# A change to a kernel

A Trainium2 kernel in Tile. Each change is traced through the code before it is run; then its result is given, and at the end why.

## The inputs

From the reference program:

~~~python
D_MODEL = 1024
BATCH = 1
SEQ = 512
DEPTH = 2
HEAD_DIM = 64
N_A_LAYERS = DEPTH // 2
N_B_LAYERS = DEPTH - N_A_LAYERS
MEM_LEN = 256
MEM_HEADS = 4
MEM_W = MEM_HEADS * HEAD_DIM
RWKV_HEADS = (D_MODEL - MEM_W) // HEAD_DIM
RWKV_W = RWKV_HEADS * HEAD_DIM
DECAY_LORA = 64
AAA_LORA = 64
GATE_LORA = 128
RWKV_SHIFT_W = 3 * RWKV_W + DECAY_LORA + AAA_LORA + GATE_LORA
A_IN_W = RWKV_SHIFT_W + MEM_W
DIL_GROUPS = ((128, 1), (512, 4), (2048, 16))
DIL_GROUP_HEADS = 4
DIL_HEADS = len(DIL_GROUPS) * DIL_GROUP_HEADS
DIL_W = DIL_HEADS * HEAD_DIM
DIL_OUT_W = DIL_GROUP_HEADS * HEAD_DIM
BLOCK = 128
NUM_BUCKETS = 32
MAX_DISTANCE = 2048
D_FF = 2816
NORM_EPS = 1e-6
LNX_EPS = 64e-5
NEG_INF = -1e30
kernel_name = 'yoco_rwkv7_dilated_macaron_hybrid'
~~~

The reference program's inputs, by name, type and shape:

~~~text
x: float32 [1, 512, 1024]
mem: float32 [1, 256, 1024]
ffn_pre_norm: float32 [2, 1024]
ffn_pre_w_in: float32 [2, 1024, 5632]
ffn_pre_w_out: float32 [2, 2816, 1024]
mix_norm: float32 [2, 1024]
ffn_post_norm: float32 [2, 1024]
ffn_post_w_in: float32 [2, 1024, 5632]
ffn_post_w_out: float32 [2, 2816, 1024]
mem_norm: float32 [2, 1024]
mem_w_kv: float32 [2, 1024, 512]
mem_q_norm: float32 [2, 64]
mem_k_norm: float32 [2, 64]
a_w_in: float32 [1, 1024, 2816]
a_shift_mu: float32 [1, 2560]
a_w0: float32 [1, 768]
a_w_up: float32 [1, 64, 768]
a_a0: float32 [1, 768]
a_a_up: float32 [1, 64, 768]
a_g_up: float32 [1, 128, 768]
a_kk_scale: float32 [1, 768]
a_k_a: float32 [1, 768]
a_r_k: float32 [1, 12, 64]
a_lnx_g: float32 [1, 768]
a_lnx_b: float32 [1, 768]
a_w_out: float32 [1, 1024, 1024]
b_w_q: float32 [1, 1024, 1024]
b_q_norm: float32 [1, 64]
b_w_out: float32 [1, 512, 1024]
kv_norm: float32 [1024]
kv_w: float32 [1024, 1536]
kv_k_norm: float32 [64]
rel_bias: float32 [32, 12]
~~~

## The kernel

This version passes the check below. Parts that the changes do not touch are left out, as marked.

~~~python
# ... lines 1 to 5 stand in the diff
from concourse import mybir
from concourse._compat import with_exitstack
F32 = mybir.dt.float32
F32R = mybir.dt.float32r
AF = mybir.ActivationFunctionType
ALU = mybir.AluOpType
AX = mybir.AxisListType
PSUM = bass.MemoryType.PSUM
P = 128
T = 512
D = 1024
KD = D // P
FF = 2816
NF = FF // P
HD = 64
NPAIR = 6
MEM = 256
C = 64
WB = 4
NCH = T // C
# ... lines 26 to 30 left out
LEVELS = (2, 4, 8, 16, 32)
def t5_buckets(dist):
    dist = np.maximum(np.asarray(dist), 0)
    large = 16 + (
        np.log(np.maximum(dist, 1).astype(np.float32) / np.float32(16.0))
        / np.float32(math.log(128.0))
        * np.float32(16.0)
    ).astype(np.int32)
    return np.where(dist < 16, dist, np.minimum(large, 31))
def constants():
# ... lines 41 to 56 stand in the diff
    for v in range(9):
        if v < 7:
            dist = (3 - v) + DIL * diff
            ok = (dist >= 0) & (dist <= 128)
        elif v == 7:
            dist, ok = DIL * diff, diff >= 0
        else:
            dist, ok = DIL * diff, (diff >= 0) & (diff % 4 == 0)
# ... lines 65 to 71 stand in the diff
    return np.ascontiguousarray(w.reshape(k // P, P, f // P, P).transpose(2, 1, 0, 3))
def swapped(n):
    return np.arange(n).reshape(-1, 2, HD)[:, ::-1].reshape(-1)
def pack(x, mem, ffn_pre_norm, ffn_pre_w_in, ffn_pre_w_out, mix_norm, ffn_post_norm, ffn_post_w_in,
         ffn_post_w_out, mem_norm, mem_w_kv, mem_q_norm, mem_k_norm, a_w_in, a_shift_mu, a_w0, a_w_up,
         a_a0, a_a_up, a_g_up, a_kk_scale, a_k_a, a_r_k, a_lnx_g, a_lnx_b, a_w_out, b_w_q, b_q_norm,
         b_w_out, kv_norm, kv_w, kv_k_norm, rel_bias):
    a = {}
# ... lines 80 to 82 left out
    order = np.concatenate([np.arange(2304, 2560)] + [
        np.concatenate([768 + j * P + np.arange(P), j * P + np.arange(P), 1536 + sw[j * P:(j + 1) * P]])
        for j in range(NPAIR)] + [np.arange(2560, 2816)])
# ... lines 86 to 92 left out
    a["wa_out"] = tiles_of(a_w_out[0][np.concatenate([sw, np.arange(768, 1024)])])
    a["wb_q"] = tiles_of(b_w_q[0])
    a["wb_out"] = tiles_of(b_w_out[0][np.r_[256:512, 0:256]])
    a["w_kv"] = tiles_of(kv_w)
    a["lo_up"] = np.concatenate([a_w_up[0], a_a_up[0]], 0)
    a["g_up"] = a_g_up[0][:, sw]
    a["rel"] = rel_bias
    vec = []
    def col(v):
        vec.append(np.asarray(v).reshape(-1, P))
        return sum(x.shape[0] for x in vec) - vec[-1].shape[0]
    at = {}
    for l in range(2):
        at[f"g{l}0"], at[f"g{l}m"], at[f"g{l}1"] = col(ffn_pre_norm[l]), col(mix_norm[l]), col(ffn_post_norm[l])
        at[f"gmem{l}"] = col(mem_norm[l])
        at[f"mq{l}"], at[f"mk{l}"] = col(np.tile(mem_q_norm[l], 2)), col(np.tile(mem_k_norm[l], 2))
    at["gkv"] = col(kv_norm)
    at["kvk"], at["bq"] = col(np.tile(kv_k_norm, 2)), col(np.tile(b_q_norm[0], 2))
    at["mu"] = col(a_shift_mu[0][order[:2560]])
    at["w0"], at["a0"], at["kks"], at["ka"] = col(a_w0[0]), col(a_a0[0]), col(a_kk_scale[0]), col(a_k_a[0])
    at["rk"] = col(a_r_k[0].reshape(-1))
    at["lg"], at["lb"] = col(a_lnx_g[0][sw]), col(a_lnx_b[0][sw])
    a["vec"] = np.concatenate(vec, 0).T
    a["cst"], a["hot"], a["neg"] = constants()
    return {k: np.ascontiguousarray(v) for k, v in a.items()}, at
BANKS = {"mm": 2, "sc": 4, "py": 2}
def chunks(t):
    return t.rearrange("p (c u) -> p c u", u=C)
def blocks(t):
    return t.rearrange("p (b c) u -> p b c u", c=2)
# ... lines 123 to 129 stand in the diff
    def __init__(self, net, gain, square=True, n=T, pool=None, tags=("uh", "ul"), sums="vector", place=None, later=False):
        self.net, self.gain, self.square, self.n, self.place = net, gain, square, n, place
        self.pool, self.tags = pool or net.xp, tags
        self.parts, self.acc = [], None
        self.sums, self.later, self.left = getattr(net.nc, sums), later, []
    def add(self, x):
        net, nc, n = self.net, self.net.nc, self.n
        j = len(self.parts)
        if self.place:
            h, l = self.place(j)
        else:
            h, l = (self.pool.tile([P, n], F32R, tag=t, bufs=KD, name=net.nm(t)) for t in self.tags)
        net.split_into(h, l, x, net.v(self.gain, j))
        self.parts.append((h, l))
        if self.square:
            self.left.append(x)
            if not self.later:
                self.squares()
    def squares(self):
        net, nc = self.net, self.net.nc
        for x in self.left:
            sq = net.xp.tile([P, T], F32, tag="sq", bufs=3, name=net.nm("sq"))[:, :self.n]
            nc.scalar.activation(sq, x, AF.Square)
            if self.acc is not None:
                self.sums.tensor_tensor(sq, sq, self.acc, op=ALU.add)
            self.acc = sq
        self.left = []
    def rstd(self, ps):
        net, nc, n = self.net, self.net.nc, self.n
        nc.tensor.matmul(ps[:, :n], net.ones, self.acc, start=True, stop=True)
        r = net.xp.tile([P, T], F32, tag="rstd", bufs=2, name=net.nm("rstd"))[:, :n]
        nc.scalar.activation(r, ps[:, :n], AF.Sqrt, bias=net.eps, scale=1.0 / D)
        nc.vector.reciprocal(r, r)
        return r
WAIT, FREE = "wait", "free"
class Meter:
    def __init__(self):
        self.clock = dict(tensor=0.0, vector=0.0, scalar=0.0, gpsimd=0.0)
# ... lines 168 to 173 stand in the diff
            n *= s
        psum = ins[0].tensor.name in self.banks
        if engine == "tensor":
# ... lines 177 to 183 stand in the diff
            return 0.1 + n * (0.0022 if op.startswith("tensor_tensor") else 0.001)
        if op == "reciprocal":
            return 0.07 + n * 0.0063
        fast = op in ("tensor_scalar", "tensor_copy") and not psum
        return 0.07 + 0.06 * extra + n * (0.00052 if fast else 0.00104)
    def note(self, engine, op, args, kw):
        aps = [a for a in list(args) + list(kw.values()) if isinstance(a, bass.AP)]
        out, ins = aps[0], aps[1:]
# ... lines 192 to 195 left out
        end = start + self.cost(engine, op, out, ins, sum(a.shape[-1] == 1 for a in ins))
# ... lines 197 to 202 left out
    def follow(self, slots, n, tile):
        slots.append(tile.tensor.name)
# ... lines 205 to 207 left out
class Engine:
    def __init__(self, meter, name, real):
        self._meter, self._name, self._real = meter, name, real
# ... lines 211 to 218 left out
class Core:
    def __init__(self, nc):
        self.meter = Meter()
        self.sync = nc.sync
        for n in self.meter.clock:
            setattr(self, n, Engine(self.meter, n, getattr(nc, n)))
def weave(meter, strands):
    live = [[0.0, None, s] for s in strands]
    for x in live:
        x[0] = meter.clock["tensor"]
    while live:
        now = meter.clock["tensor"]
# ... lines 231 to 236 left out
        meter.end = max(now, cur[0])
# ... lines 238 to 244 left out
        elif said is WAIT:
            cur[0] = meter.end
def until(test):
    if not test():
        yield test
def run(gen):
    for _ in gen:
        pass
class Net:
    def __init__(self, tc, ctx, ap, at):
        self.tc, self.nc, self.ap, self.at = tc, Core(tc.nc), ap, at
        self.meter = self.nc.meter
        self.cp = ctx.enter_context(tc.tile_pool(name="const", bufs=1))
        self.wp = ctx.enter_context(tc.tile_pool(name="weights", bufs=2))
# ... lines 259 to 262 left out
    def nm(self, s):
        self.n += 1
        return f"{s}_{self.n}"
    def take(self, pool, shape, dtype, tag, bufs):
        t = pool.tile(shape, dtype, tag=tag, bufs=bufs, name=self.nm(tag))
        if pool.space == PSUM:
            self.meter.banks.add(t.tensor.name)
        self.meter.follow(self.slots.setdefault((id(pool), tag), []), bufs, t)
        return t
    def load_vectors(self):
        nc = self.nc
        self.vec = self.cp.tile(list(self.ap["vec"].shape), F32, name="vec")
        nc.sync.dma_start(self.vec, self.ap["vec"])
# ... lines 276 to 282 left out
    def load_constants(self):
        nc = self.nc
        width = self.ap["cst"].shape[1]
# ... lines 286 to 288 left out
        for n, w in zip(CONST_N, CONST_W):
            setattr(self, n, t[:, off:off + w])
            off += w
    def v(self, name, j=0):
        c = self.at[name] + j
        return self.vec[:, c:c + 1]
    def weight(self, src):
        nc = self.nc
        nb = src.shape[1]
# ... lines 298 to 302 left out
        lo = self.take(self.wp, [P, WB, P], F32R, "wlo", 4)[:, :nb]
        nc.scalar.activation(hi, raw, AF.Copy)
        self.split += 1
        eng = nc.vector if self.split % 2 and not self.busy_vector else nc.gpsimd
        eng.tensor_tensor(lo, raw, hi.bitcast(F32), op=ALU.subtract)
        return hi, lo
    busy_vector = False
    ready = ()
    def dense(self, jobs, mov, side=1):
        nk = jobs[0][1].shape[1]
        for c in range(0, nk, WB):
            for g in range(0, len(jobs), side):
                two = [(ps, *self.weight(src[:, c:min(c + WB, nk)])) for ps, src in jobs[g:g + side]]
                for k in range(c, min(c + WB, nk)):
                    xh, xl = mov[k]
                    first, last = k == 0, k == nk - 1
# ... lines 319 to 323 left out
    def split_into(self, hi, lo, src, gain=None):
# ... lines 325 to 331 left out
    def add_state(self, old, j, ps, nexts, dst, scale=None, permute=False, x=None):
# ... lines 333 to 345 left out
    def ffn(self, xin, which, u, nexts, dst, permute=False, before=(), within=None, after=None):
        nc, tc = self.nc, self.tc
        w1, w2 = self.ap[f"w1_{which}"], self.ap[f"w2_{which}"]
        with ExitStack() as ctx:
            hp = ctx.enter_context(tc.tile_pool(name=self.nm("ffn"), bufs=2, reuse_waits="tile"))
            pp = ctx.enter_context(tc.tile_pool(name=self.nm("ffnps"), bufs=8, space=PSUM, reuse_waits="tile"))
            def bank():
                return self.take(pp, [P, T], F32, "fps", 8)
            h = []
            lead = [(bank(), bank()) for _ in range(2)]
            run(self.dense([(b, w1[m + i * NF]) for m in range(2) for i, b in enumerate(lead[m])], u.parts, 2))
            r = u.rstd(bank())
            for m in range(NF):
# ... lines 359 to 370 left out
                gs = hp.tile([P, T], F32, tag="gs", name=self.nm("gs"))
                nc.vector.tensor_tensor(gs, g, r, op=ALU.mult)
                nc.scalar.activation(gs, gs, AF.Silu)
                hm = hp.tile([P, T], F32, tag="hm", name=self.nm("hm"))
                nc.vector.tensor_tensor(hm, up, gs, op=ALU.mult)
                hh = hp.tile([P, T], F32R, tag="hh", bufs=NF, name=self.nm("hh"))
                hl = hp.tile([P, T], F32R, tag="hl", bufs=NF, name=self.nm("hl"))
                self.split_into(hh, hl, hm)
                h.append((hh, hl))
            for j in range(KD):
                ps = bank()
                old = self.xp.tile([P, T], F32, tag="xin", bufs=2, name=self.nm("xin"))
# ... lines 383 to 388 left out
    def memory_operand(self, layer, tmp, bank, place, to):
        nc = self.nc
        u = Operand(self, f"gmem{layer}", n=MEM, place=place)
        for j in range(KD):
            x = tmp()
            nc.sync.dma_start(x, self.ap["memT"][:, j])
            u.add(x)
            yield WAIT
        to.append(u)
        for _ in range(8):
            yield FREE
        to.append(u.rstd(bank("sc")))
    def memory_kv(self, layer, tmp, bank, operand, out):
        nc = self.nc
        u, r, w = *operand, self.ap[f"wmem_{layer}"]
        kh, vt = out
        tiles = [bank("mm")[:, :MEM] for _ in range(4)]
        for j in (0, 2):
            yield from self.dense([(tiles[j], w[j]), (tiles[j + 1], w[j + 1])], u.parts)
        for j, ps in enumerate(tiles):
            t = tmp()
            nc.vector.tensor_tensor(t, ps, r, op=ALU.mult)
            if j < 2:
                yield from self.head_norm(kh[:, j], t, self.v(f"mk{layer}"), tmp, bank, MEM)
            else:
                yield WAIT
                tp = bank("sc")[:, :MEM]
                for b in range(2):
                    nc.tensor.transpose(tp[:, b * P:(b + 1) * P], t[:, b * P:(b + 1) * P], self.ident)
                nc.scalar.activation(vt[:, :, (j - 2) * P:(j - 1) * P], tp.rearrange("p (b u) -> p b u", u=P), AF.Copy)
                yield FREE
    def head_norm(self, out, t, gain, tmp, bank, n):
# ... lines 421 to 424 left out
        ps = bank("sc")[:, :n]
        nc.tensor.matmul(ps, self.same, sq, start=True, stop=True)
        nc.scalar.activation(sq, ps, AF.Sqrt, bias=self.eps, scale=1.0 / HD)
        yield WAIT
        yield from self.invert(sq)
        nc.vector.scalar_tensor_tensor(out, t, gain, sq, op0=ALU.mult, op1=ALU.mult)
        yield WAIT
    def invert(self, t):
        for c in range(0, t.shape[-1], P):
            self.nc.vector.reciprocal(t[:, c:c + P], t[:, c:c + P])
            yield WAIT
    def memory_attention(self, e, qn, kv, pool, bank, outs):
        nc = self.nc
        kh, vt = kv
        for j in range(2):
            yield from until(lambda: j in qn)
            rows = own(e)
            for h in range(2):
                lg = bank("sc", (P, 2, MEM))
                for i in range(2):
                    b = 2 * h + i
                    nc.tensor.matmul(lg[:, i], qn[j][rows, b * P:(b + 1) * P], kh[rows, j], start=True, stop=True,
                                     skip_group_check=True)
                mx = pool.tile([P, 2], F32, tag="mx", bufs=4, name=self.nm("mx"))
                sm = pool.tile([P, 2], F32, tag="sm", bufs=4, name=self.nm("sm"))
                nc.vector.tensor_reduce(mx, lg, axis=AX.X, op=ALU.max)
                nc.vector.tensor_scalar(mx, mx, -0.125, None, op0=ALU.mult)
                pr = self.big(*self.probs, (P, 2, MEM))
                for i in range(2):
                    nc.scalar.activation(pr[:, i], lg[:, i], AF.Exp, bias=mx[:, i:i + 1], scale=0.125,
# ... lines 455 to 457 left out
                for i in range(2):
                    nc.vector.tensor_scalar(pr[:, i], pr[:, i], sm[:, i:i + 1], None, op0=ALU.mult)
                yield WAIT
                pt = bank("sc", (P, 2, MEM))
                for k in range(2):
                    for i in range(2):
                        nc.tensor.transpose(pt[:, k, i * P:(i + 1) * P], pr[:, i, k * P:(k + 1) * P], self.ident)
                ptb = self.tmp().rearrange("p (k u) -> p k u", k=2)
                nc.scalar.activation(ptb, pt, AF.Copy)
                yield WAIT
                po = bank("sc")[:, :MEM]
                for k in range(2):
                    nc.tensor.matmul(po[rows], vt[:, k, j * P + e * HD:j * P + (e + 1) * HD], ptb[:, k],
                                     start=k == 0, stop=k == 1, skip_group_check=True)
                nc.scalar.activation(outs[j][rows, h * MEM:(h + 1) * MEM], po[rows], AF.Copy)
                yield FREE
    def mixer_a(self, xin, u, kv, mid, nexts, dst, after):
        nc, tc = self.nc, self.tc
        w = self.ap["wa_in"]
        with ExitStack() as ctx:
            pool = ctx.enter_context(tc.tile_pool(name="mixa", bufs=1, reuse_waits="tile"))
            pp = ctx.enter_context(tc.tile_pool(name="psa", bufs=2, space=PSUM, reuse_waits="tile"))
            def bank(tag, shape=(P, T)):
                return self.take(pp, list(shape), F32, tag, BANKS[tag])
            self.bank, self.pool, self.tmps, self.probs = bank, pool, 8, ("krv", 6)
# ... lines 483 to 496 stand in the diff
                if b is None:
                    nc.vector.tensor_scalar(t, src, m, None, op0=ALU.mult)
                else:
                    nc.vector.tensor_scalar(t, src, m, b, op0=ALU.mult, op1=ALU.add)
                return t
            self.cols = dict(hw0=derived("w0", 0.5), ha0=derived("a0", 0.5), nkks=derived("kks", -1.0),
                             hka=derived("ka", 0.5), oka=derived("ka", -0.5, 1.0))
            om = [self.big("y", 8) for _ in range(2)]
# ... lines 505 to 510 stand in the diff
            ys = []
            def shifted(ps, m, out):
                p = pool.tile([P, T + 1], F32, tag="pshift", bufs=2, name=self.nm("p"))
                nc.gpsimd.memset(p[:, 0:1], 0.0)
                nc.vector.tensor_tensor(p[:, 1:], ps, rr[0], op=ALU.mult)
                d = self.tmp()
                nc.gpsimd.tensor_tensor(d, p[:, :T], p[:, 1:], op=ALU.subtract)
                nc.vector.scalar_tensor_tensor(out, d, self.v("mu", m), p[:, 1:], op0=ALU.mult, op1=ALU.add)
            def projections():
                ps = [bank("mm"), bank("mm")]
                for i, step in enumerate(self.dense([(ps[0], w[0]), (ps[1], w[1])], u.parts, 2)):
                    if i == 4:
                        rr.append(u.rstd(bank("sc")))
                    yield step
                shifted(ps[0], 0, self.lo)
                nc.scalar.activation(self.lo[:HD], self.lo[:HD], AF.Tanh)
                shifted(ps[1], 1, self.gl)
                nc.scalar.activation(self.gl, self.gl, AF.Tanh, scale=0.5)
                nc.vector.tensor_scalar(self.gl, self.gl, 0.5, 0.5, op0=ALU.mult, op1=ALU.add)
                for j in range(NPAIR):
                    yield from until(lambda: j < 2 or self.made[j - 2])
                    self.lora[j] = pool.tile([P, 2, P], F32, tag="lora", bufs=3, name=self.nm("lora"))
                    nc.sync.dma_start(self.lora[j][:, 0], self.ap["lo_up"][:, j * P:(j + 1) * P])
                    nc.sync.dma_start(self.lora[j][:, 1], self.ap["g_up"][:, j * P:(j + 1) * P])
                    tiles = []
                    for i in range(3):
                        ps = bank("mm")
                        yield from self.dense([(ps, w[2 + 3 * j + i])], u.parts)
                        t = self.big("krv", 6)
                        shifted(ps, 2 + 3 * j + i, t)
                        tiles.append(t)
                    self.krv[j] = tiles
                for i in range(2):
                    ps = bank("mm")
                    yield from self.dense([(ps, w[20 + i])], u.parts)
                    nc.vector.tensor_tensor(om[i], ps, rr[0], op=ALU.mult)
                    q.append(om[i])
            qn = {}
            def memory(e):
                yield from until(lambda: len(q) > e)
                yield from self.head_norm(om[e], q[e], self.v("mq0"), self.tmp, bank, T)
                qn[e] = om[e]
                yield from until(lambda: self.made[NPAIR - 1])
                yield from self.memory_attention(e, qn, kv, pool, bank, om)
            def spare():
                return tuple(self.xp.tile([P, T], F32R, tag=t, bufs=KD, name=self.nm(t)) for t in ("uh", "ul"))
            def prepare():
# ... lines 558 to 567 stand in the diff
                    y = self.big("y", 8)
                    yield from self.rwkv_finish(j, y)
                    ys.append(y)
            def first_pass():
                yield from until(lambda: len(ys) >= NPAIR - 1)
                parts = [spare() for _ in ys[:NPAIR - 1]]
                for p, y in zip(parts, ys):
                    self.split_into(*p, y)
                    yield WAIT
                yield from self.project_out(xin, parts, 0, "wa_out", bank, [], mid)
            self.busy_vector = True
            weave(self.meter, [finish(), scan(0), scan(1), prepare(), memory(0), memory(1), projections(), first_pass()])
            pairs = [self.big("AR", 2, (P, 2, T), F32R) for _ in range(2)]
            parts = [(t[:, 0], t[:, 1]) for t in pairs] + [tuple(self.big("krv", 6, dtype=F32R) for _ in range(2))]
            for p, y in zip(parts, (ys[5], om[0], om[1])):
                self.split_into(*p, y)
            run(self.project_out(mid, parts, 5, "wa_out", bank, nexts, dst, ("py", "mm", "sc", "sc"), 4, ys + om))
            self.busy_vector = False
            after()
    def big(self, tag, bufs=1, shape=(P, T), dtype=F32):
        return self.take(self.pool, list(shape), dtype, tag, bufs)
    def tmp(self):
        return self.big("tmp", self.tmps)
    def turned(self, src):
        ps = self.bank("sc", (P, 4, P))
        for b in range(4):
            self.nc.tensor.transpose(ps[:, b], src(b), self.ident)
        return ps
    def rwkv_prepare(self, j):
        nc = self.nc
        vec, gp, act, pe = nc.vector, nc.gpsimd, nc.scalar, nc.tensor
# ... lines 599 to 612 stand in the diff
        sq = self.tmp()
        act.activation(sq, k, AF.Square, scale=col["nkks"])
        L = self.tmp()
        vec.tensor_tensor_scan(L, self.reset, lw, 0.0, op0=ALU.mult, op1=ALU.add)
        yield WAIT
        E = self.big("E", 2, (P, NCH, C + 1))
        gp.memset(E[:, :, 0:1], 1.0)
        act.activation(E[:, :, 1:], chunks(L), AF.Exp)
        yield WAIT
        Ei = self.tmp()
        act.activation(Ei, L, AF.Exp, scale=-1.0)
        ss = self.bank("sc")
        pe.matmul(ss, self.same, sq, start=True, stop=True)
# ... lines 626 to 628 left out
        vec.tensor_scalar(inv, inv, 1e-12, None, op0=ALU.max)
        yield from self.invert(inv)
        kk = inv
        vec.scalar_tensor_tensor(kk, k, col["nkks"], inv, op0=ALU.mult, op1=ALU.mult)
        yield WAIT
        AR = self.big("AR", 2, (P, 4, 2, P))
        gp.tensor_tensor(half(AR[:, :, 0, :]), half(kk.rearrange("p (b u) -> p b u", u=P)), blocks(E[:, :, 0:C]),
                         op=ALU.mult)
        b2 = self.tmp()
        vec.scalar_tensor_tensor(b2, ta, 1.0, kk, op0=ALU.add, op1=ALU.mult)
        yield WAIT
        beta = self.big("beta")
        vec.scalar_tensor_tensor(beta, b2, -0.5, Ei, op0=ALU.mult, op1=ALU.mult)
        yield WAIT
        vec.tensor_scalar(ta, ta, col["hka"], col["oka"], op0=ALU.mult, op1=ALU.add)
        gp.tensor_tensor(half(AR[:, :, 1, :]), half(r.rearrange("p (b u) -> p b u", u=P)), blocks(E[:, :, 1:]),
                         op=ALU.mult)
        yield WAIT
        k2 = ta
        vec.tensor_tensor(k2, k, ta, op=ALU.mult)
        yield WAIT
        kappa = self.big("kappa")
        gp.tensor_tensor(kappa, k2, Ei, op=ALU.mult)
        rk = b2
        vec.scalar_tensor_tensor(rk, r, self.v("rk", j), k2, op0=ALU.mult, op1=ALU.mult)
        yield WAIT
        ps = self.turned(lambda b: v[:, b * P:(b + 1) * P])
        vt = self.big("vt", 2, (P, 4, P))
        act.activation(vt, ps, AF.Copy)
        yield WAIT
        bon = self.bank("sc")
        pe.matmul(bon, self.other, rk, start=True, stop=True)
        bv = self.big("bv", 2)
# ... lines 662 to 792 stand in the diff
        vec.scalar_tensor_tensor(y0, mean, -1.0 / HD, y0, op0=ALU.mult, op1=ALU.add)
        sq = self.tmp()
        act.activation(sq, y0, AF.Square)
        yield WAIT
        var = self.bank("sc")
        pe.matmul(var, self.same, sq, start=True, stop=True)
        act.activation(sq, var, AF.Sqrt, bias=self.epsx, scale=1.0 / HD)
        yield WAIT
        yield from self.invert(sq)
        vec.scalar_tensor_tensor(y0, y0, self.v("lg", j), sq, op0=ALU.mult, op1=ALU.mult)
        yield WAIT
        vec.scalar_tensor_tensor(y0, y0, self.v("lb", j), bv, op0=ALU.add, op1=ALU.add)
        g = self.bank("sc")
        pe.matmul(g, self.lora[j][:, 1], self.gl, start=True, stop=True)
        yield WAIT
        vec.tensor_tensor(y, g, y0, op=ALU.mult)
        yield WAIT
    def project_out(self, xin, parts, first, wname, bank, nexts, dst, tags=("mm",), ahead=1, room=()):
        w, olds = self.ap[wname], []
        for j in range(0, KD, 2):
            while len(olds) < min(j + 2 * ahead, KD):
                olds.append(self.tmp())
                self.nc.sync.dma_start(olds[-1], xin[:, len(olds) - 1])
            ps = [bank(tags[j // 2 % len(tags)]) for _ in range(2)]
            yield from self.dense([(ps[i], w[j + i][:, first:first + len(parts)]) for i in range(2)], parts)
            for i in range(2):
                self.add_state(olds[j + i], j + i, ps[i], nexts, dst, x=room[j + i] if room else None)
    def reload(self, operand, src):
        for j in range(KD):
            x = self.xp.tile([P, T], F32, tag="xin", bufs=2, name=self.nm("xin"))
            self.nc.sync.dma_start(x, src[:, j])
            operand.add(x)
            yield FREE
    def bias_rows(self, rows, dst, pool, bank):
# ... lines 827 to 830 left out
        for c in range(0, n, T):
            w = min(T, n - c)
            hot = pool.tile([32, T], F32, tag="hot", bufs=2, name=self.nm("hot"))[:, :w]
            nc.sync.dma_start(hot, self.ap["hot"][:, c:c + w])
            neg = pool.tile([12, T], F32, tag="neg", bufs=2, name=self.nm("neg"))[:, :w]
            nc.sync.dma_start(neg, self.ap["neg"][:, c:c + w])
            yield FREE
            ps = bank("sc")[:12, :w]
            nc.tensor.matmul(ps, rel, hot, start=True, stop=True)
            nc.vector.tensor_tensor(neg, neg, ps, op=ALU.add)
            nc.sync.dma_start(rows[:, c:c + w], neg)
            yield FREE
        for h, v, n in [x for j in range(4) for x in ((j, 0, 7), (4 + j, 7, 1), (8 + j, 8, 1))]:
            nc.sync.dma_start(dst[:, h % 4, v * 256:(v + n) * 256],
                              rows[h:h + 1, v * 256:(v + n) * 256].broadcast_to([P, n * 256]))
    def mixer_b(self, xin, u, rkv, ukv, kv, bdram, mid, nexts, dst, after):
        nc, tc = self.nc, self.tc
        wq, wkv = self.ap["wb_q"], self.ap["w_kv"]
        with ExitStack() as ctx:
            pool = ctx.enter_context(tc.tile_pool(name="mixb", bufs=1, reuse_waits="tile"))
            pp = ctx.enter_context(tc.tile_pool(name="psb", bufs=2, space=PSUM, reuse_waits="tile"))
            def bank(tag, shape=(P, T)):
                return self.take(pp, list(shape), F32, tag, BANKS[tag])
# ... lines 854 to 860 left out
            nc.vector.tensor_scalar(gain, self.v("bq"), 0.125, None, op0=ALU.mult)
            kh = pool.tile([P, 6, T], F32, name="kh")
            vt = pool.tile([P, 4, 768], F32, name="vt")
            q = [pool.tile([P, T], F32, name=self.nm("qn")) for _ in range(8)]
            om = [pool.tile([P, T], F32, name=self.nm("yb")) for _ in range(4)]
            rr = []
            done = set()
            def project(kind, m):
                ps = bank("mm")
                src, par = (wq[m], u.parts) if kind == "q" else (wkv[m + 6 * (kind == "v")], ukv.parts)
                for i, step in enumerate(self.dense([(ps, src)], par)):
                    if i == 4 and not rr:
                        rr.append(u.rstd(bank("sc")))
                    yield step
                t = q[m] if kind == "q" and m >= 6 else self.tmp()
                nc.vector.tensor_tensor(t, ps, rr[0] if kind == "q" else rkv, op=ALU.mult)
                later.append((kind, m, t))
            later = []
            def projections():
                for s in range(2):
                    for kind in "qkv":
                        for m in (s, 2 + s, 4 + s):
                            yield from until(lambda: len(later) < 3)
                            yield from project(kind, m)
                    if s == 0:
                        for m in (6, 7):
                            yield from project("q", m)
            def settle():
                n = 0
                while n < 20:
                    yield from until(lambda: later)
                    kind, m, t = later.pop(0)
                    n += 1
                    if kind == "v":
                        yield WAIT
                        ps = self.turned(lambda b: t[:, b * P:(b + 1) * P])
                        nc.scalar.activation(vt[:, :, m * P:(m + 1) * P], ps, AF.Copy)
                        yield WAIT
                    elif kind == "k":
                        yield from self.head_norm(kh[:, m], t, self.v("kvk"), self.tmp, bank, T)
                    elif m < 6:
                        yield from self.head_norm(q[m], t, gain, self.tmp, bank, T)
                    done.add((kind, m))
            def dilated(par):
                for unit in range(par, 16, 3):
                    j, t = unit // 4, unit % 4
                    yield from until(lambda: all((k, 2 * g + j // 2) in done for k in "kvq" for g in range(3)))
                    rows = own(j % 2)
                    if True:
                        qs = slice(t * P, (t + 1) * P)
                        ps0 = bank("sc")
                        nc.tensor.matmul(ps0, q[j // 2][rows, qs], kh[rows, j // 2], start=True, stop=True)
                        ps1 = bank("sc", (P, 2, P))
                        for g in range(2):
                            m = 2 * (g + 1) + j // 2
                            nc.tensor.matmul(ps1[:, g], q[m][rows, qs], kh[rows, m, qs], start=True, stop=True,
                                             skip_group_check=True)
                        s = pool.tile([P, 6, P], F32, tag="prob", bufs=3, name=self.nm("prob"))
# ... lines 919 to 933 left out
                        pt = pool.tile([P, 6, P], F32, tag="probT", bufs=2, name=self.nm("probT"))
# ... lines 935 to 957 left out
            def operands(ks):
                out = []
                for k in ks:
                    out.append(tuple(ukv.pool.tile([P, T], F32R, tag=t, bufs=KD, name=self.nm(t)) for t in ukv.tags))
# ... lines 962 to 971 left out
def trunk(tc, at, ap, out):
    nc = tc.nc
    with ExitStack() as ctx:
# ... lines 975 to 982 left out
        with tc.tile_pool(name="first", bufs=1, reuse_waits="tile") as pool:
# ... lines 984 to 1006 left out
        pool, kv, before, after = memory(0)
# ... lines 1008 to 1013 left out
        pool, kv, before, after = memory(1)
        with pool as p:
# ... lines 1016 to 1019 left out
            with tc.tile_pool(name="shared", bufs=1, reuse_waits="tile") as pool:
# ... lines 1021 to 1025 left out
def kernel(**inputs):
    import concourse.bacc as bacc
    from concourse.bass_utils import run_bass_kernel_spmd
    arrays, at = pack(**{k: np.asarray(v) for k, v in inputs.items()})
# ... lines 1030 to 1038 left out
~~~

## The check

Each version is built for the chip and then run in the instruction-level simulator with its race detector on. The run must end, and the outputs must be finite and agree with the reference within bounds. A version can fail by a data race, a semaphore race, a deadlock, NaN or inf, wrong values, a read of memory that it has not written, or a refusal by the build. The simulator fills memory that was never written with NaN and refuses most reads of bytes that still belong to an earlier tile. Tile gives a tile its slot at its first write; tiles of one tag take their slots in the order in which the code first writes them, while other ready work may be reordered; a deadlock over slots is found when the kernel is built.

## Change 1, to the kernel above

~~~diff
--- before.py
+++ after.py
@@ -1,5 +1,5 @@
 import math
-from contextlib import ExitStack
+from contextlib import ExitStack, contextmanager
 import numpy as np
 import concourse.bass as bass
 import concourse.tile as tile
@@ -41,16 +41,14 @@
     f = np.float32
     i = np.arange(P)
     same = (i[:, None] // HD == i[None, :] // HD).astype(f)
-    s, t = i[:, None], i[None, :]
-    chunk = s // C == t // C
-    strict, incl = (chunk & (s < t)).astype(f), (chunk & (s <= t)).astype(f)
-    lvl = []
+    ident = np.eye(P, dtype=f)
+    cols = [ident, same, 1.0 - same, np.ones((P, P), f)]
+    s, t = np.arange(C)[:, None], np.arange(C)[None, :]
+    pairs = [s < t, s <= t, (s // 2 == t // 2) & (s % 2 == 0) & (t % 2 == 1)]
     for b in LEVELS:
-        lvl.append(((s // (2 * b) == t // (2 * b)) & (s // b % 2 == 1) & (t // b % 2 == 0)).astype(f))
-    first = ((s // 2 == t // 2) & (s % 2 == 0) & (t % 2 == 1)).astype(f)
-    ident = np.eye(P, dtype=f)
-    stack = np.concatenate([np.eye(HD, dtype=f)] * 2, 0)
-    cols = [ident, same, 1.0 - same, np.ones((P, P), f), strict, incl, first, *lvl, stack]
+        pairs.append((s // (2 * b) == t // (2 * b)) & (s // b % 2 == 1) & (t // b % 2 == 0))
+    pairs.append(s == t)
+    cols += [np.concatenate([m.astype(f)] * 2, 0) for m in pairs]
     hot, neg = np.zeros((32, 9, 256), f), np.full((12, 9, 256), NEG, f)
     m = np.arange(255)
     diff = 127 - m
@@ -65,7 +63,7 @@
         hot[t5_buckets(dist)[ok], v, m[ok]] = 1.0
         neg[:, v, m[ok]] = 0.0
     return np.concatenate(cols, 1), hot.reshape(32, 9 * 256), neg.reshape(12, 9 * 256)
-CONST_W = [P, P, P, P, 2 * P, P, *([P] * len(LEVELS)), HD]
+CONST_W = [P, P, P, P, 2 * C, C, *([C] * len(LEVELS)), C]
 CONST_N = ["ident", "same", "other", "ones", "mprod", "first", *[f"lvl{b}" for b in LEVELS], "stack"]
 def tiles_of(w):
     k, f = w.shape
@@ -123,7 +121,7 @@
 def half(t):
     return t.rearrange("p b (c u) -> p b c u", u=C)
 def wide(t):
-    return t.unsqueeze(1).broadcast_to([P, 4, P])
+    return t.unsqueeze(1).broadcast_to([P, NCH, C])
 def own(e):
     return slice(e * HD, (e + 1) * HD)
 class Operand:
@@ -168,6 +166,7 @@
         self.written, self.read = {}, {}
         self.end = 0.0
         self.banks = set()
+        self.ways, self.small = 1, False
     def cost(self, engine, op, out, ins, extra):
         n = 1
         for s in (ins[0] if op == "tensor_reduce" else out).shape[1:]:
@@ -177,7 +176,9 @@
             if op == "transpose":
                 return n * 0.00083 + 0.003
             passes = 4 if ins[1].dtype == F32 else 1
-            return max(n * passes * 0.000417 * (0.6 if out.shape[0] < P else 1), 0.055) + 0.003
+            small = self.ways > 1
+            turn, self.small = 0.1 * (small != self.small), small
+            return turn + max(n * passes * 0.000417, 0.105) / self.ways + 0.003
         if engine == "scalar":
             return (0.05 if psum else 0.09) + 0.08 * extra + n * 0.00083
         if engine == "gpsimd":
@@ -483,14 +484,6 @@
             self.reset = pool.tile([P, T], F32, name="reset")
             nc.gpsimd.memset(self.reset, 1.0)
             nc.gpsimd.memset(self.reset.rearrange("p (c u) -> p c u", u=C)[:, :, 0:1], 0.0)
-            self.tok = {}
-            for n in ("beta", "kappa"):
-                self.tok[n] = pool.tile([P, 4, 2, P], F32, name=f"{n}tok")
-                nc.gpsimd.memset(self.tok[n], 0.0)
-            self.products = [[pool.tile([P, 4, 2, P], F32, name=self.nm("prod")) for _ in range(2)] for _ in range(2)]
-            for two in self.products:
-                for t in two:
-                    nc.gpsimd.memset(t, 0.0)
             def derived(name, m, b=None):
                 t = pool.tile([P, NPAIR], F32, name=self.nm(name))
                 src = self.vec[:, self.at[name]:self.at[name] + NPAIR]
@@ -505,6 +498,7 @@
             self.lo, self.gl = pool.tile([P, T], F32, name="lo"), pool.tile([P, T], F32, name="gl")
             q, rr = [], []
             self.lora = {}
+            self.shared = False
             self.krv = [None] * NPAIR
             self.made = [None] * NPAIR
             self.solved = {}
@@ -558,10 +552,10 @@
                 for j in range(NPAIR):
                     yield from until(lambda: self.krv[j] and (j < 2 or len(ys) > j - 2))
                     yield from self.rwkv_prepare(j)
-            def scan(e):
-                for j in range(NPAIR):
+            def scan(par):
+                for j in range(par, NPAIR, 2):
                     yield from until(lambda: self.made[j])
-                    yield from self.rwkv_solve(j, e)
+                    yield from self.rwkv_solve(j)
             def finish():
                 for j in range(NPAIR):
                     yield from until(lambda: self.made[j])
@@ -599,14 +593,13 @@
         col = {n: t[:, j:j + 1] for n, t in self.cols.items()}
         k, r, v = self.krv[j]
         lora = self.lora[j]
-        zw = self.bank("sc")
-        pe.matmul(zw, lora[:HD, 0], self.lo[:HD], start=True, stop=True)
+        zw, za = self.bank("sc"), self.bank("sc")
+        with self.packed(2):
+            pe.matmul(zw, lora[:HD, 0], self.lo[:HD], start=True, stop=True)
+            pe.matmul(za, lora[HD:, 0], self.lo[HD:], start=True, stop=True)
         lw = self.tmp()
         act.activation(lw, zw, AF.Tanh, bias=col["hw0"], scale=0.5)
         vec.tensor_scalar(lw, lw, -0.5 * DECAY, -0.5 * DECAY, op0=ALU.mult, op1=ALU.add)
-        yield WAIT
-        za = self.bank("sc")
-        pe.matmul(za, lora[HD:, 0], self.lo[HD:], start=True, stop=True)
         ta = self.tmp()
         act.activation(ta, za, AF.Tanh, bias=col["ha0"], scale=0.5)
         yield WAIT
@@ -662,131 +655,152 @@
         vec.tensor_tensor(bv, bon, v, op=ALU.mult)
         yield WAIT
         self.made[j] = dict(E=E, AR=AR, beta=beta, kappa=kappa, vt=vt, bv=bv)
-    def rwkv_solve(self, j, e):
+    def rwkv_solve(self, j):
         nc = self.nc
         vec, gp, act, pe = nc.vector, nc.gpsimd, nc.scalar, nc.tensor
         d = self.made[j]
         AR, beta, kappa, vt = d["AR"], d["beta"], d["kappa"], d["vt"]
-        mine, vals = own(e), own(1 - e)
-        MA, MB = self.products[e]
-        for b0 in (0, 2):
-            ps = self.bank("sc", (P, 2, 2, 2, C))
-            for b in range(2):
-                for q, t in enumerate((beta, kappa)):
+        spots = [(e, b, c) for e in range(2) for b in range(4) for c in range(2)]
+        mask = self.mprod.rearrange("p (q u) -> p q u", q=2).unsqueeze(1).broadcast_to([P, 4, 2, C])
+        M = []
+        for t, name in ((beta, "mb"), (kappa, "mk")):
+            ps = [self.bank("sc", (P, 4, 2, C)) for _ in range(2)]
+            with self.packed(4):
+                for b in range(4):
                     for c in range(2):
-                        at = (b0 + b) * P + c * C
-                        pe.matmul(ps[own(c), b, q], t[mine, at:at + C], AR[mine, b0 + b, :, own(c)], start=True,
-                                  stop=True, skip_group_check=True)
+                        for e in range(2):
+                            at = b * P + c * C
+                            pe.matmul(ps[e][own(c), b], t[own(e), at:at + C], AR[own(e), b, :, own(c)], start=True,
+                                      stop=True, skip_group_check=True)
+            m = self.big(name, 2, (P, 2, 4, 2, C))
+            for e in range(2):
+                vec.tensor_tensor(m[:, e], ps[e], mask, op=ALU.mult)
+            M.append(m)
             yield FREE
-            for i, m in enumerate((MA, MB)):
-                for c in range(2):
-                    mask = self.mprod[own(c), i * P + c * C:i * P + (c + 1) * C]
-                    vec.tensor_tensor(m[own(c), b0:b0 + 2, :, own(c)], ps[own(c), :, :, i],
-                                      mask.unsqueeze(1).unsqueeze(1).broadcast_to([C, 2, 2, C]), op=ALU.mult)
+        yield WAIT
+        Ab = M[0][:, :, :, 0].rearrange("p e b u -> p (e b) u")
+        TT = self.big("TT", 2, (P, 8, C))
+        gp.tensor_tensor(TT, Ab, wide(self.first), op=ALU.mult)
+        gp.tensor_tensor(TT, TT, wide(self.stack), op=ALU.add)
+        turned = {}
+        for n in ("beta", "kappa"):
+            ps = self.turned(lambda b: d[n][:, b * P:(b + 1) * P])
+            turned[n] = self.big(f"{n}tok", 2, (P, 4, P))
+            act.activation(turned[n], ps, AF.Copy)
             yield FREE
         yield WAIT
-        ps = self.bank("sc", (P, 4, P))
-        for b in range(4):
-            pe.transpose(ps[:, b, :HD], AR[mine, b, 0], self.ident[mine, mine])
-        SA = self.big("SA", 2, (P, 4, P))
-        act.activation(SA[:, :, mine], ps[:, :, :HD], AF.Copy)
-        TT = self.big("TT", 2, (P, 4, P))
-        gp.tensor_tensor(TT, MA[:, :, 0], wide(self.first), op=ALU.mult)
-        gp.tensor_tensor(TT, TT, wide(self.ident), op=ALU.add)
-        yield WAIT
         for lv in LEVELS:
-            tn = self.big("tx", 3, (P, 4, P))
+            tn = self.big("tx", 3, (P, 8, C))
             vec.transpose(tn.rearrange("p b u -> p (b u)"), TT.rearrange("p b u -> p (b u)"))
             yield WAIT
-            ps = self.bank("sc", (P, 4, P))
-            for b in range(4):
-                pe.matmul(ps[:, b], MA[:, b, 0], tn[:, b], start=True, stop=True, skip_group_check=True)
-            X = self.big("tx", 3, (P, 4, P))
+            ps = self.bank("sc", (P, 8, C))
+            with self.packed(2):
+                for e, b, c in spots:
+                    i = 4 * e + b
+                    pe.matmul(ps[own(c), i], M[0][own(c), e, b, 0], tn[own(c), i], start=True, stop=True,
+                              skip_group_check=True)
+            X = self.big("tx", 3, (P, 8, C))
             vec.tensor_tensor(X, ps, wide(getattr(self, f"lvl{lv}")), op=ALU.mult)
             yield WAIT
-            ps = self.bank("sc", (P, 4, P))
-            for b in range(4):
-                pe.matmul(ps[:, b], X[:, b], TT[:, b], start=True, stop=True, skip_group_check=True)
+            ps = self.bank("sc", (P, 8, C))
+            with self.packed(2):
+                for e, b, c in spots:
+                    i = 4 * e + b
+                    pe.matmul(ps[own(c), i], X[own(c), i], TT[own(c), i], start=True, stop=True, skip_group_check=True)
             vec.tensor_tensor(TT, TT, ps, op=ALU.add)
             yield WAIT
-        ps = self.bank("sc", (P, 4, P))
-        for b in range(4):
-            pe.matmul(ps[:, b, :HD], MA[:, b, 1], vt[:, b, vals], start=True, stop=True, skip_group_check=True)
-        act.activation(SA[:, :, vals], ps[:, :, :HD], AF.Copy)
-        yield WAIT
-        ps = self.bank("sc", (P, 4, P))
-        for b in range(4):
-            pe.matmul(ps[:, b], TT[:, b], SA[:, b], start=True, stop=True, skip_group_check=True)
-        wu = self.big("WU", 2, (P, 4, P))
-        act.activation(wu, ps, AF.Copy)
-        yield WAIT
-        self.solved[j, e] = wu, MB
+        yield from until(lambda: not self.shared)
+        self.shared = True
+        SA = self.big("SA", 1, (P, 2, 4, P))
+        ps = self.turned(lambda b: AR[:, b, 0])
+        act.activation(SA[:, :, :, :C].rearrange("p e b u -> p b e u"), ps.rearrange("p b (e u) -> p b e u", e=2),
+                       AF.Copy)
+        ps = self.bank("sc", (P, 8, C))
+        with self.packed(2):
+            for e, b, c in spots:
+                pe.matmul(ps[own(c), 4 * e + b], M[1][own(c), e, b, 0], vt[own(c), b, own(1 - e)], start=True, stop=True,
+                          skip_group_check=True)
+        act.activation(SA[:, :, :, C:], ps.rearrange("p (e b) u -> p e b u", e=2), AF.Copy)
+        yield WAIT
+        self.shared = False
+        wu = self.big("WU", 2, (P, 2, 4, P))
+        ps = [self.bank("sc", (P, 4, P)) for _ in range(2)]
+        with self.packed(2):
+            for e, b, c in spots:
+                pe.matmul(ps[e][own(c), b], TT[own(c), 4 * e + b], SA[own(c), e, b], start=True, stop=True,
+                          skip_group_check=True)
+        for e in range(2):
+            act.activation(wu[:, e], ps[e], AF.Copy)
+        yield WAIT
+        self.solved[j] = wu, M, turned
+    @contextmanager
+    def packed(self, ways):
+        self.meter.ways = ways
+        yield
+        self.meter.ways = 1
     def rwkv_finish(self, j, y):
         nc = self.nc
         vec, gp, act, pe = nc.vector, nc.gpsimd, nc.scalar, nc.tensor
         d = self.made[j]
         E, AR, vt, bv = d["E"], d["AR"], d["vt"], d["bv"]
-        for n in ("beta", "kappa"):
-            ps = self.turned(lambda b: d[n][:, b * P:(b + 1) * P])
-            for c in range(2):
-                act.activation(self.tok[n][c * C:(c + 1) * C, :, c], ps[c * C:(c + 1) * C], AF.Copy)
+        yield from until(lambda: j in self.solved)
+        wu, (Mb, Mk), tok = self.solved[j]
+        tb, tk = tok["beta"], tok["kappa"]
+        spots = [(b, c, e) for b in range(4) for c in range(2) for e in range(2)]
+        kg = [self.bank("sc", (P, 2, 4, C)) for _ in range(2)]
+        with self.packed(4):
+            for b, c, e in spots:
+                pe.matmul(kg[c][own(e), 0, b], wu[own(c), e, b, :C], Mb[own(c), e, b, 1], start=b == 0, stop=False,
+                          skip_group_check=True)
+            for b, c, e in spots:
+                if 0 < 2 * b + c < NCH - 1:
+                    pe.matmul(kg[c][own(e), 1, b], wu[own(c), e, b, :C], tb[own(c), b, own(e)], start=False,
+                              stop=b == 3, skip_group_check=True)
+        pt = self.big("pt", 1, (P, 2, 4, C))
+        G = self.big("G", 1, (P, 2, 4, C))
+        for c in range(2):
+            vec.tensor_tensor(pt[:, c], kg[c][:, 0], AR[:, :, 1, own(c)], op=ALU.add)
+            vec.tensor_tensor(G[:, c, 1 - c:4 - c], kg[c][:, 1, 1 - c:4 - c],
+                              self.stack.unsqueeze(1).broadcast_to([P, 3, C]), op=ALU.add)
+        yield FREE
+        py = [self.bank("py", (P, 2, 4, C)) for _ in range(2)]
+        with self.packed(4):
+            for b, c, e in spots:
+                pe.matmul(py[c][own(1 - e), 0, b], wu[own(c), e, b, C:], Mb[own(c), e, b, 1], start=b == 0, stop=False,
+                          skip_group_check=True)
+            for b, c, e in spots:
+                pe.matmul(py[c][own(1 - e), 0, b], vt[own(c), b, own(1 - e)], Mk[own(c), e, b, 1], start=False,
+                          stop=False, skip_group_check=True)
+            for b, c, e in spots[::-1]:
+                if 2 * b + c < NCH - 1:
+                    pe.matmul(py[c][own(e), 1, b], tb[own(c), b, own(e)], wu[own(c), e, b, C:], start=False, stop=False,
+                              skip_group_check=True)
+                    pe.matmul(py[c][own(e), 1, b], tk[own(c), b, own(e)], vt[own(c), b, own(1 - e)], start=False,
+                              stop=False, skip_group_check=True)
+        H = self.big("H", 1, (P, NCH, C))
+        def readout(i):
+            b, c = divmod(i, 2)
+            for e in range(2):
+                pe.matmul(py[c][own(1 - e), 0, b], H[own(e), i], pt[own(e), c, b], start=False, stop=i >= NCH - 2,
+                          skip_group_check=True)
+        for i in range(1, NCH):
+            b, c = divmod(i - 1, 2)
+            act.activation(H[:, i], py[c][:, 1, b], AF.Copy, scale=E[:, i - 1, C:])
             yield WAIT
-        tb, tk = self.tok["beta"], self.tok["kappa"]
-        yield from until(lambda: (j, 0) in self.solved)
-        py, G = [None] * 2, [None] * 2
-        pt = self.big("pt")
-        G = self.big("G", 1, (P, NCH, HD))
-        H = self.big("H", 1, (P, NCH, HD))
-        for e in range(2):
-            yield from until(lambda: (j, e) in self.solved)
-            wu, MB = self.solved[j, e]
-            mine, vals = own(e), own(1 - e)
-            ps = self.bank("py")
-            py[e] = ps
-            for b in range(4):
-                pe.matmul(ps[:, b * P:(b + 1) * P], wu[:, b], MB[:, b, 0], start=b == 0, stop=False,
-                          skip_group_check=True)
-            vec.tensor_tensor(pt[mine].rearrange("p (b u) -> p b u", u=P),
-                              ps[mine].rearrange("p (b u) -> p b u", u=P), AR[mine, :, 1], op=ALU.add)
-            yield FREE
-            for b in range(4):
-                pe.matmul(ps[vals, b * P:(b + 1) * P], vt[:, b, vals], MB[:, b, 1], start=False, stop=False,
-                          skip_group_check=True)
-            yield FREE
-            gps = self.bank("sc", (P, NCH, HD))
-            for b in range(4):
-                pe.matmul(gps[mine, 2 * b:2 * b + 2], wu[:, b, mine], tb[:, b, :, mine], start=True, stop=True,
-                          skip_group_check=True)
-            vec.tensor_tensor(G[mine, :NCH - 1], gps[mine, :NCH - 1],
-                              self.stack[mine].unsqueeze(1).broadcast_to([HD, NCH - 1, HD]), op=ALU.add)
-            yield FREE
-            z = ps[mine].rearrange("p (c u) -> p c u", u=HD)
-            for c in range(NCH - 1):
-                pe.matmul(z[:, c], tb[:, c // 2, c % 2, mine], wu[:, c // 2, vals], start=c == 0, stop=False,
-                          skip_group_check=True)
-                pe.matmul(z[:, c], tk[:, c // 2, c % 2, mine], vt[:, c // 2, vals], start=False, stop=False,
-                          skip_group_check=True)
-                if c % 3 == 2:
-                    yield FREE
-        yield WAIT
-        for c in range(1, NCH + 1):
-            for e in range(2):
-                mine, vals = own(e), own(1 - e)
-                z = py[e][mine].rearrange("p (c u) -> p c u", u=HD)
-                if 1 < c < NCH:
-                    pe.matmul(z[:, c - 1], G[mine, c - 1], H[mine, c - 1], start=False, stop=False,
-                              skip_group_check=True)
-                if c < NCH:
-                    act.activation(H[mine, c], z[:, c - 1], AF.Copy, scale=E[mine, c - 1, C:])
-            for e in range(2):
-                mine, vals = own(e), own(1 - e)
-                if c > 1:
-                    pe.matmul(py[e][vals, (c - 1) * C:c * C], H[mine, c - 1], pt[mine, (c - 1) * C:c * C],
-                              start=False, stop=c == NCH, skip_group_check=True)
+            b, c = divmod(i, 2)
+            with self.packed(4):
+                if i < NCH - 1:
+                    for e in range(2):
+                        pe.matmul(py[c][own(e), 1, b], G[own(e), c, b], H[own(e), i], start=False, stop=i >= NCH - 3,
+                                  skip_group_check=True)
+                if i > 1:
+                    readout(i - 1)
+                if i == NCH - 1:
+                    readout(i)
             yield WAIT
         y0 = self.tmp()
-        for e in range(2):
-            act.activation(y0[own(1 - e)], py[e][own(1 - e)], AF.Copy)
+        for c in range(2):
+            act.activation(y0.rearrange("p (b c u) -> p b c u", c=2, u=C)[:, :, c], py[c][:, 0], AF.Copy)
         yield WAIT
         mean = self.bank("sc")
         pe.matmul(mean, self.same, y0, start=True, stop=True)
~~~

### Trace

**Step 1. The hunks in order.**
1. Imports `contextmanager`.
2. `constants`: the masks become [128, 64], one 64×64 mask stacked twice.
3. `CONST_W` becomes 4×128, 128, 64, 5×64, 64.
4. `wide` broadcasts to [P, 8, 64].
5. `Meter` gains `ways` and `small`, which alter the order of `weave`.
6. The zeroed tiles `tok` and `products` go, with six memsets.
7. `self.shared` is added.
8. `scan(par)` takes every second pair.
9. `zw` and `za` take two "sc" banks together; one WAIT goes.
10. `rwkv_solve` handles both heads: tags mb, mk, betatok, kappatok (2 slots), SA (1), TT, WU (2), tx (3).
11. `rwkv_finish`: `kg` in two "sc" banks, `py` indexed by `c`, new `readout`.

**Step 2. Constants.** The columns sum to 512 + 9×64 = 1088; `CONST_W` sums to 512+128+64+320+64 = 1088. `mprod` is strict then inclusive, matching q=0 (AR part 0) and q=1. With `beta` as lhsT, `Mb[...,0]` is the old `MA[:,:,0]` and `Mb[...,1]` the old `MB[:,:,0]`; `Mk` likewise for `kappa`. Every later use follows that mapping.

**Step 3. SBUF space, per partition.** Removed: 8 + 16 KiB, and 4 KiB of slots for SA. Added: mb 8, mk 8, two token tags 4 each, WU from 4 to 8, SA 4. Both sides are 32 KiB, counting 4 KiB for the old WU in neither, so the total is unchanged: 28 removed, 8+8+8+4 = 28 plus SA 4 gives 32 added. The corrected figure is growth of 4 KiB. The whole total cannot be formed because allocations are left out.

**Step 4. Row tiles in one bank.** The Trainium skill, page "PSUM — Partial Sum Buffer", states that different row tiles may not use one bank at once, that the measured collision is within one bank × quadrant, and, for pairs of two different engines, that different quadrants of a bank run clean. The row tile is the start partition of the operands.
- `zw`/`za`: rows 0 and 64, separate banks.
- Products: `ps[e]` takes only rows `own(e)`.
- Level loops, SA, WU: `ps[own(c), i]` takes rows `own(c)`. Two row tiles share a bank, but row 0 writes partitions 0–63 and row 64 writes 64–127.
- `kg[c]`: rows `own(c)` only.
- `py[c]`, first phase: rows `own(c)` only.

**Step 5. The recurrence in `py`.** Does one quadrant now see two row tiles back to back? The G matmul writes partitions `own(e)` from rows `own(e)`. `readout` writes partitions `own(1-e)` from rows `own(e)`.
- i=1: G into `py[1]`. Partitions 0–63 now get row 0, where phase one used row 64. This matmul reads `H[:,1]`, copied from `py[0][:,1,0]`. Because of `spots[::-1]`, the last phase-one matmuls are b=0, c=0 into `py[0]`. The Trainium skill, page "TensorE: Matmul & The Clock Gate", states that matmuls start and end in program order, so all writes to `py[1]` have ended by then.
- i=2: G into `py[0]`, `readout(1)` into `py[1]`. Both follow the copy of `H[:,2]` from `py[1]`, which waited for G(1).
- i=3: G into `py[1]` needs `H[:,3]`, which waits for G(2) and, by bank tracking of `py[0]`, nothing later. `readout(1)` was issued after G(2), so its end is not implied by that chain alone. G(3) for e=0 writes `py[1]` partitions 0–63 from row 0; `readout(1)` for e=1 wrote them from row 64.

**Step 6. Testing that pair.** The next question is whether anything orders `readout(1)` before G(3). The ScalarE copy of `H[:,3]` reads `py[0]`; its last TensorE writers are G(2). ScalarE's earlier copy of `H[:,2]` read `py[1]` before `readout(1)`, which orders the wrong way. G(3) therefore waits on a semaphore whose chain starts at G(2), while `readout(1)` e=0, e=1 follow G(2) directly on the queue. In time, the ScalarE round trip covers them; by semaphore, only queue order joins them. Instructions of other strands may fall between, but none is certain.

The same shape appears at i=7 without the risk: `readout(6)` goes to `py[0]`, `readout(7)` to `py[1]`. `readout(6)` follows G(6) in `py[0]` only after `H[:,7]`, copied from `py[0]`, has waited for G(6); `readout(7)` follows `readout(5)` with the same row-to-partition map. Whether `readout(6)` itself waits holds through bank tracking against that ScalarE read.

The pair in Step 5 recurs at i=4, 5, 6. The columns differ (part 0 against part 1), which the bank rule disregards. This is a possible conflict, dependent on whether Tile's wait for G(2) or its tick covers the adjacent matmuls; the printed lines do not settle it.

**Step 7. Written-bits.** `kg[c]`, b=0: `start` clears the bank for quadrants `own(e)`, and e=0, 1 cover all four. Later b and part 1 find clear bits and overwrite. In `py[c]` the same holds with `own(1-e)`; the second loop adds; part 1 overwrites with `tb`, then adds `tk`. No second `start` clears an open group.

**Step 8. Unwritten reads.** `kg[0]` part 1 is written for b=1..3 and read at `1:4`; `kg[1]` for b=0..2 and read at `0:3`. G is used for i=1..6, exactly those. `H[:,i]` for i=1..7 reads chunks 0..6, all written; `H[:,0]` is never read. SA gets both halves. M, TT and the token tiles are written whole, so the memsets are not missed.

**Step 9. Values.** The 32×32 block transpose of each 64×64 block suffices, since before level 32 TT is diagonal in 32-blocks and chunk starts are multiples of 32. `wu[..., :C]` holds key features and `wu[..., C:]` values; output lands on `own(1-e)` as before. `y0` column order b, c, u matches chunk 2b+c.

**Step 10. Slots.** `prepare(j)` waits for `len(ys) > j-2`, so two-slot tags of solve j find solve j−2 finished in code order. `beta` has one slot, and its readers moved from finish into solve. `prepare(j+1)` writes `beta` several yields in; solve j reads it in its first two phases. If the new write were traced early, the old tile's readers would need "sc" banks; the choice rule of `weave` is left out. `shared` is cleared before the WU matmuls with no yield between, so SA's reads precede the next write. "tx": `tn` and `X` are each held over one WAIT by two strands, at most one live each after its reader, within 3 slots. No "sc" bank is held over a yield in the new code.

**Step 11. Weighing.** No fault is certain. Values, bits and first reads close. The riskiest new access is G(i) into `py[c]` after `readout(i-2)` from the other row tile; the line that separates them is `act.activation(H[:, i], py[c][:, 1, b], ...)`, a full ScalarE round trip, together with matmul completion in order. A reported bank conflict ranks first among possible faults, then space or slot refusal. The forecast is a pass, with moderate confidence.

Verdict before the run: it passes the check (chance of passing: 57 in 100).

### Result

The version failed with a data race.

~~~text
PsumBankConflict: PSUM bank conflict (core 0): PE WRITE(py_905_4192) and the earlier PE WRITE(py_905_4192) both use PSUM bank 7, partitions 0-31, and nothing orders them: the earlier instruction is PE instruction #2349 and engine PE is only synchronized with PE instructions through #2347. PSUM collision: two Tensor Engine matmuls from different row tiles (stationary operands at SBUF partitions 64 and 0, tiling mode 64x64) write the same PSUM bank quadrant (partitions 0-63 and 0-63) without ordering. The PE array runs different row tiles of one tiling mode concurrently; on trn2 this is NRT error 1004 (PSUM_COLLISION) at 4 or more fp32 columns per matmul and silently wrong sums at 1-2 columns.
Prior Instruction I-4283 :  PE Matmult out=[dt.float32@py_905_4192_set:[[512, 64], [1, 64]]] in=[dt.float32@pt_902_4185_set+33024:[[512, 64], [1, 64]], dt.float32@H_906_4253_set+32832:[[512, 64], [1, 64]]] start_tensor_calc=False stop_tensor_calc=False tile_size=(64, 64) tile_position=(64, 0) 
Current Instruction I-4303 :  PE Matmult wait:S[Activation_49]>=298 out=[dt.float32@py_905_4192_set+320:[[512, 64], [1, 64]]] in=[dt.float32@H_906_4253_set+192:[[512, 64], [1, 64]], dt.float32@G_903_4186_set+320:[[512, 64], [1, 64]]] start_tensor_calc=False stop_tensor_calc=False tile_size=(64, 64) tile_position=(0, 0) 
~~~

## Trying a fix

Step 6 found this pair. PE #2349 (I-4283) is `readout(1)`, e=1, from partition 64; I-4303 is G(3), e=0, from partition 0. Waiting for Activation 298 covers only through G(2), #2347. Issuing `readout(i - 1)` before G(i) puts it inside the next copy's wait.

~~~diff
--- before.py
+++ after.py
@@ -790,10 +790,10 @@
             b, c = divmod(i, 2)
             with self.packed(4):
+                if i > 1:
+                    readout(i - 1)
                 if i < NCH - 1:
                     for e in range(2):
                         pe.matmul(py[c][own(e), 1, b], G[own(e), c, b], H[own(e), i], start=False, stop=i >= NCH - 3,
                                   skip_group_check=True)
-                if i > 1:
-                    readout(i - 1)
                 if i == NCH - 1:
                     readout(i)
~~~

The copy of `H[:, i + 1]` waits for G(i), now behind `readout(i - 1)`, so G(i+1) is ordered after both. The moved `readout(i - 1)` must itself follow G(i-1); it relies on same-bank tracking against the copy of `H[:, i]`. Order within each bank, flags and slots stay the same. The risks are a scheduler that puts G(i) first and a value or race fault in the parts not yet reached. A pass is likely. Chance of passing: 82 in 100.

The patched version passed the check.

The patched version passed, so the run confirms that no bank conflict is left that the check reports and that the values hold; it was not run on a chip. The swap cures the fault: `readout(i - 1)` now lies before the G matmul that the next copy waits for. It gives up only the earlier place of G(i) on the TensorE queue. The order of writes within each `py` bank is unchanged, and the printed code shows no other place to mend.

## Why change 1 failed

The rule stands in the message and in the Trainium skill, page "PSUM — Partial Sum Buffer": different row tiles of one tiling mode must not write one bank × quadrant without synchronization; queue order is not enough.

Before the change, `py` was indexed by head, and in the recurrence both matmuls into `py[e]` took their rows from `own(e)`, so one row tile wrote each bank. Indexing by `c` brought both row tiles into one bank. The hazard is real on trn2; whether these two matmuls overlap on a chip is not run.

The trace in hindsight. Steps 5 and 6 found the exact pair; the weighing went wrong. Step 6 established "by semaphore, only queue order joins them", then closed with "the printed lines do not settle it". They do: the copy into `H[:, 3]` reads only `py[0]`, whose last writers are G(2), and no wait in this recurrence before G(3) reaches the later `readout(1)`. The doubt assumed a wait might cover later matmuls.

Step 11 then counted "a full ScalarE round trip, together with matmul completion in order" as ordering. Elapsed time is not synchronization, and Step 4 had already cited the rule for row tiles. Only a chance wait from another strand could close the gap. Step 11 did rank the bank conflict first among faults; its "No fault is certain" and the forecast of a pass were false.

Step 3 contradicted itself: its "the total is unchanged" was false. Removed: 8 + 16 = 24 KiB. Added: mb 8, mk 8, token tags 8, WU +4, SA unchanged at 4, so 28. Growth of 4 KiB stands for these tiles; the narrower constants free 2 KiB (1600 to 1088 columns), which was missed.

To carry over. Where matmuls from different row tiles of one tiling mode write the same PSUM bank and quadrant, check that an explicit drain stands between them or that the later one waits on a semaphore chain that starts at or after the earlier one in TensorE order. Queue order and a round trip through another engine that began earlier do not count.
